# A change to a kernel

A Trainium2 kernel in raw Bass. Each change is traced through the code before it is run; then its result is given, and at the end why.

## The inputs

From the reference program:

~~~python
D_MODEL = 2048
BATCH = 1
SEQ = 256
DEPTH = 2
CHUNK = 64
LN_EPS = 1e-5
ALPHA = (2 * DEPTH) ** 0.25
BETA = (8 * DEPTH) ** -0.25
N_EVEN = (DEPTH + 1) // 2
N_ODD = DEPTH // 2
CONV_CH = D_MODEL // 2
CONV_WIDTH = 31
HGRN_HEADS = 8
HGRN_DK = 128
HGRN_DV = (D_MODEL // 2) // HGRN_HEADS
HGRN_KDIM = HGRN_HEADS * HGRN_DK
HGRN_VDIM = HGRN_HEADS * HGRN_DV
FOX_HEADS = 8
FOX_DH = 128
FOX_WIDTH = FOX_HEADS * FOX_DH
FOX_QBLOCK = 128
CA_HEADS = 8
CA_DH = 128
CA_WIDTH = CA_HEADS * CA_DH
CA_LEFT_CHUNKS = 8
CA_BAND = (CA_LEFT_CHUNKS + 1) * CHUNK
REL_CLIP = 256
REL_TABLE = (CHUNK - 1) + REL_CLIP + 1
D_FF = 4 * D_MODEL
EVEN_IN = 2 * CONV_CH + 2 * HGRN_KDIM + 2 * HGRN_VDIM
ODD_IN = 3 * FOX_WIDTH + FOX_HEADS + 3 * CA_WIDTH
kernel_name = 'hybrid_conv_hgrn2_fox_chunkattn_trunk'
_drawn_inputs = setup_inputs
def setup_inputs(seed: int = 0) -> dict:
    key = jax.random.key(seed)
    ks = jax.random.split(key, 19)
    f32 = jnp.float32
    def nrm(k, shape, scale):
        return scale * jax.random.normal(k, shape, f32)
    return {
        'x': nrm(ks[0], (BATCH, SEQ, D_MODEL), 1.0),
        'ev_w_in': nrm(ks[1], (N_EVEN, D_MODEL, EVEN_IN), D_MODEL ** -0.5),
        'ev_conv_w': nrm(ks[2], (N_EVEN, CONV_WIDTH, CONV_CH), CONV_WIDTH ** -0.5),
        'ev_conv_b': nrm(ks[3], (N_EVEN, CONV_CH), 0.02),
        'ev_conv_ln_g': 1.0 + nrm(ks[4], (N_EVEN, CONV_CH), 0.1),
        'ev_conv_ln_b': nrm(ks[5], (N_EVEN, CONV_CH), 0.02),
        'hgrn_lb_logits': nrm(ks[6], (N_EVEN + 1, HGRN_KDIM), 0.1),
        'ev_gnorm_g': 1.0 + nrm(ks[7], (N_EVEN, HGRN_VDIM), 0.1),
        'ev_w_out': nrm(ks[8], (N_EVEN, CONV_CH + HGRN_VDIM, D_MODEL), (CONV_CH + HGRN_VDIM) ** -0.5 * BETA),
        'od_w_in': nrm(ks[9], (N_ODD, D_MODEL, ODD_IN), D_MODEL ** -0.5),
        'fox_b_f': 3.0 + nrm(ks[10], (N_ODD, FOX_HEADS), 0.5),
        'rel_bias': nrm(ks[11], (N_ODD, CA_HEADS, REL_TABLE), 0.5),
        'od_w_out': nrm(ks[12], (N_ODD, FOX_WIDTH + CA_WIDTH, D_MODEL), (FOX_WIDTH + CA_WIDTH) ** -0.5 * BETA),
        'ln_mix_g': 1.0 + nrm(ks[13], (DEPTH, D_MODEL), 0.1),
        'ln_mix_b': nrm(ks[14], (DEPTH, D_MODEL), 0.02),
        'mlp_w1': nrm(ks[15], (DEPTH, D_MODEL, D_FF), D_MODEL ** -0.5),
        'mlp_w2': nrm(ks[16], (DEPTH, D_FF, D_MODEL), D_FF ** -0.5 * BETA),
        'ln_mlp_g': 1.0 + nrm(ks[17], (DEPTH, D_MODEL), 0.1),
        'ln_mlp_b': nrm(ks[18], (DEPTH, D_MODEL), 0.02),
    }
def setup_inputs(seed=0):
    import zlib
    import numpy as np
    out = dict(_drawn_inputs(seed))
    spreads = {}
    factors = {'ev_conv_b': 8.0,
     'ev_conv_ln_g': 3.05,
     'ev_conv_ln_b': 8.0,
     'hgrn_lb_logits': 8.0,
     'ev_gnorm_g': 3.743,
     'fox_b_f': 36.92,
     'rel_bias': 3.23}
    for name, (base, spread) in spreads.items():
        noise = np.random.default_rng([zlib.crc32(name.encode()), seed]).standard_normal(out[name].shape)
        drawn = base * np.exp(spread * noise) if base else spread * noise
        out[name] = jnp.asarray(drawn.astype(out[name].dtype))
    for name, factor in factors.items():
        out[name] = (out[name] * factor).astype(out[name].dtype)
    return out
~~~

## The kernel

This version passes the check below. Parts that the changes do not touch are left out, as marked.

~~~python
from contextlib import ExitStack
import concourse.bass as bass
from concourse import mybir
F32, F32R, I8 = mybir.dt.float32, mybir.dt.float32r, mybir.dt.int8
ACT, ALU, AX = mybir.ActivationFunctionType, mybir.AluOpType, mybir.AxisListType
D = 2048
S = 256
P = 128
RT = S // P
KT = D // P
N = 512
CK = 2
CPT = KT // CK
# ... lines 14 to 17 left out
HEADS, DH = 8, 128
HG = 4
KDIM = HEADS * DH
REL_TABLE = 320
CHUNK = 64
D_FF = 4 * D
FB = D_FF // D
SCALE = float(DH) ** -0.5
NEG = -3.0e38
LEVELS = 7
F_MIN = 2.0 ** -63
F_COL, Q_COL, I_COL, G_COL = 2 * CONV_CH + KDIM, 2 * CONV_CH, 2 * CONV_CH + 2 * KDIM, 2 * CONV_CH + 3 * KDIM
EVEN_TILES = [CONV_CH, 0, F_COL, Q_COL, CONV_CH + N, N, I_COL, G_COL,
              F_COL + N, Q_COL + N, G_COL + N, I_COL + N]
FOX_F = 3 * KDIM
# ... lines 33 to 38 stand in the diff
        return 4 + (s % 4 == 0)
    if s <= LEVEL_SLOT[0] + 20:
        return 2
    return (5 if s < 68 else 3) + s % 2
EVEN_OUT = [[8, 9, 10, 11], list(range(8)), [12, 13, 14, 15]]
ODD_OUT = [list(range(4)), list(range(4, 12)), list(range(12, 16))]
PART_CHUNKS = [len(part) // CK for part in EVEN_OUT]
PARTS = len(PART_CHUNKS)
NT = D // N
IN_SLOTS = 12 * CPT
PART_SLOT = [IN_SLOTS + NT * sum(PART_CHUNKS[:q]) for q in range(PARTS)]
LAYER_SLOTS = IN_SLOTS + NT * KT // CK
MLP_SLOTS = FB * 2 * NT * CPT
LAYER_TILES, MLP_TILES = 12 + PARTS * NT, FB * 2 * NT
# ... lines 53 to 57 left out
RING = 4
DEEP = 2 * RING
C_GAP = 48
def c_lo_tiles(c_lo, k0, n):
    assert k0 == KT - 1 or k0 + n < KT
    start = k0 * S + (C_GAP if k0 == KT - 1 else 0)
    return c_lo[:, start:start + n * S].rearrange("p (k t) -> p k t", k=n)
def c_lo_runs(k0, n):
    return [(k0, n - 1), (KT - 1, 1)] if k0 + n == KT else [(k0, n)]
# ... lines 67 to 84 left out
    for layer in range(DEPTH):
# ... lines 86 to 101 left out
def trunk(nc, x, ev_w_in, ev_conv_w, ev_conv_b, ev_conv_ln_g, ev_conv_ln_b, hgrn_lb_logits, ev_gnorm_g, ev_w_out,
          od_w_in, fox_b_f, rel_bias, od_w_out, ln_mix_g, ln_mix_b, mlp_w1, mlp_w2, ln_mlp_g, ln_mlp_b, out):
    w_in, w_out = [ev_w_in[0], od_w_in[0]], [ev_w_out[0], od_w_out[0]]
    with ExitStack() as ctx:
# ... lines 106 to 113 left out
        x_hi = sb("x_hi", [P, KT, S], F32R)
        x_lo = sb("x_lo", [P, KT, S], F32R)
        before_c = sb("before_c", [P, 16], F32)
        c_hi = sb("c_hi", [P, KT, S], F32R)
        c_lo = sb("c_lo", [P, KT * S + C_GAP], F32R)
# ... lines 119 to 124 left out
        scr = sb("scr", [P, 14800], F32)
# ... lines 126 to 135 left out
        h_turned = [u.rearrange("p r n -> p (r n)").rearrange("p (m t) -> p m t", m=4) for u in urow]
# ... lines 137 to 168 left out
        Fc = cut(RT * HEADS)
# ... lines 170 to 173 left out
        rel = cut(HEADS * S).rearrange("p (h j) -> p h j", h=HEADS)
        sel = cut(HEADS * P).rearrange("p (h c) -> p h c", h=HEADS)
        ones = cut(S)
        tri = cut(S)
        WF = KT * HEADS + P - HEADS
        wf = cut(WF)
# ... lines 180 to 184 left out
        factor = sb("factor", [P, FB], F32)
        wf_hi = sb("wf_hi", [P, WF], F32R)
        wf_lo = sb("wf_lo", [P, WF], F32R)
# ... lines 188 to 190 left out
        gemm = [ctx.enter_context(nc.psum_tensor(f"gemm{i}", [P, RT, N], F32)) for i in range(2)]
        pair = [ctx.enter_context(nc.psum_tensor(f"pair{i}", [P, RT * N], F32)) for i in range(2)]
        quad = [p[:, :].rearrange("p (k t) -> p k t", k=4) for p in pair]
# ... lines 194 to 202 left out
        const_loaded, gn_loaded, odd_loaded, lnp_loaded = sem("const_loaded"), sem("gn_loaded"), sem("odd_loaded"), sem("lnp_loaded")
# ... lines 204 to 210 left out
        relu_done, h_row, h_hi, h_ready = sem("relu_done"), sem("h_row"), sem("h_hi"), sem("h_ready")
# ... lines 212 to 222 left out
        wf_hi_ready, wf_ready, z_sum, za_ready = sem("wf_hi_ready"), sem("wf_ready"), sem("z_sum"), sem("za_ready")
# ... lines 224 to 245 left out
        def _(sp):
# ... lines 247 to 251 left out
            for layer in range(DEPTH):
# ... lines 253 to 270 left out
                with sp.Fori(0, FB) as b:
# ... lines 272 to 290 left out
        def _(pool):
            n = [0]
            def link(ins):
                n[0] += 1
                ins.then_inc(pool_link, 1)
                pool.wait_ge(pool_link, n[0])
            def row(dst, src, width, s):
                pool.dma_start(dst, src.rearrange("(o n) -> o n", o=1).broadcast_to([P, width])).then_inc(s, 16)
            def ln_params(which):
                g, b = [(ln_mix_g[0], ln_mix_b[0]), (ln_mlp_g[0], ln_mlp_b[0]),
                        (ln_mix_g[1], ln_mix_b[1]), (ln_mlp_g[1], ln_mlp_b[1])][which]
                row(lnp[:, 0, :], g, D, lnp_loaded)
                row(lnp[:, 1, :], b, D, lnp_loaded)
            def odd_constants():
                pool.dma_start(wf[:, 0:KT * HEADS].rearrange("p (k h) -> p k h", k=KT),
                               od_w_in[0, :, FOX_F:FOX_F + HEADS].rearrange("(k p) h -> p k h", p=P)).then_inc(odd_loaded, 16)
                pool.dma_start(bf[0:HEADS, :], fox_b_f.rearrange("o h -> h o")).then_inc(odd_loaded, 16)
                for lo in range(2):
                    j0 = CHUNK if lo == 0 else 0
                    base = rel_bias[0, 0:1, lo * CHUNK - CHUNK + j0:lo * CHUNK - CHUNK + j0 + 1]
                    pool.dma_start(rel[lo * CHUNK:(lo + 1) * CHUNK, :, j0:S],
                                   bass.AP(base.tensor, base.offset, [[1, CHUNK], [REL_TABLE, HEADS], [1, S - j0]])
                                   ).then_inc(odd_loaded, 16)
                pool.memset(rel[0:CHUNK, :, 0:CHUNK], NEG)
                pool.memset(wf[:, KT * HEADS:], 0.0)
                pool.memset(ones, 1.0)
                link(pool.memset(sel, 0.0))
                link(pool.memset(tri, 0.0))
                pool.affine_select(out=sel, in_=sel, compare_op=ALU.not_equal, fill=1.0, base=0,
                                   pattern=[[-1, HEADS], [0, P]], channel_multiplier=1).then_inc(odd_consts, 1)
                pool.affine_select(out=tri[:, P:S], in_=tri[:, P:S], compare_op=ALU.is_ge, fill=NEG, base=0,
                                   pattern=[[-1, P]], channel_multiplier=1).then_inc(odd_consts, 1)
            def inverse_root(which):
                for r in range(RT):
                    pool.wait_ge(var_ready, 2 + RT * (which - 1) + r + 1)
                    pool.tensor_tensor(rstd[:, r, :], mv[:, r, 1:2], mhalf[:, 0:1], ALU.pow).then_inc(rstd_ready, 1)
            link(pool.memset(ident[:, :], 0.0))
            pool.affine_select(out=ident[:, :], in_=ident[:, :], compare_op=ALU.not_equal, fill=1.0, base=0,
                               pattern=[[-1, P]], channel_multiplier=1).then_inc(consts, 1)
            link(pool.memset(imask[:, :], 0))
            link(pool.affine_select(out=imask[:, :], in_=imask[:, :], compare_op=ALU.not_equal, fill=1.0, base=0,
                                    pattern=[[-1, P]], channel_multiplier=1))
            link(pool.memset(masks[:, :, :], 1))
            for lv in range(LEVELS):
                h = CHUNK >> lv
                m = masks[:, lv, :].rearrange("p (g r) -> p g r", r=h)
                link(pool.affine_select(out=m, in_=m, compare_op=ALU.is_ge, fill=0.0, base=0,
                                        pattern=[[-2 * h, CHUNK // h], [0, h]], channel_multiplier=1))
                link(pool.affine_select(out=m, in_=m, compare_op=ALU.is_ge, fill=0.0, base=h - 1,
                                        pattern=[[2 * h, CHUNK // h], [0, h]], channel_multiplier=-1))
            link(pool.memset(rstm[:, :], 1.0))
            link(pool.memset(rstm[:, :].rearrange("p (g t) -> p g t", t=P)[:, :, 0:1], 0.0))
# ... lines 343 to 348 left out
            link(pool.memset(A, 0.0))
# ... lines 350 to 358 left out
            def channel_sum(src, half):
# ... lines 360 to 363 left out
                link(pool.tensor_tensor(a, four[:, 0:2, :], four[:, 2:4, :], ALU.add))
# ... lines 365 to 384 left out
            for which in range(1, 4):
# ... lines 386 to 388 left out
                else:
                    pool.wait_ge(h_row, FB * NT * (which // 2) + 2 * NT)
# ... lines 391 to 396 left out
        def _(act):
            at = [0]
            n = [0]
            def link(ins):
                n[0] += 1
                ins.then_inc(act_link, 1)
                act.wait_ge(act_link, n[0])
            def split(s):
# ... lines 405 to 407 left out
                act.activation(hi_of_chunk(s), raw[:, s % RING], ACT.Copy).then_inc(hi_ready, 1)
# ... lines 409 to 415 left out
            def hi_of(p, name, dst, done):
                act.wait_ge(pair_full[p], USE[p][name] + 1)
                act.activation(dst, quad[p][:, 0:dst.shape[1], :], ACT.Copy).then_inc(done, 1)
            def x_piece_hi(which, i):
                k0, n_ = FIRST[i]
                hi_of(i % 2, ("x", which, i), x_hi[:, k0:k0 + n_, :], xt_hi)
            def row_hi(which, n):
# ... lines 423 to 425 left out
                act.activation(x_hi[:, k0:k0 + n_, r * P:(r + 1) * P], row_quad(n)[:, 0:n_, :], ACT.Copy
# ... lines 427 to 447 left out
            def forget(half, s0, i):
# ... lines 449 to 461 left out
                link(ins)
# ... lines 463 to 484 left out
            def out_rows(half):
# ... lines 486 to 488 left out
                act.activation(orow, pair[1][:, :], ACT.Copy).then_inc(o_row, 1)
# ... lines 490 to 500 left out
            def group_hi(name, k0):
                hi_of(0, name, c_hi[:, k0:k0 + 4, :], cat_hi)
# ... lines 503 to 508 left out
            for s in range(38, SLOT_MLP[0]):
# ... lines 510 to 514 left out
                    k = s - base - 1
                    if k >= 0 and k % 2 == 0 and k <= 2 * LEVELS:
                        exps(half, k // 2)
                if s == 43:
                    act.wait_ge(pad_ready, 1)
                    evac(0, 4, urow[0], ACT.Sigmoid, gate_ready)
                if s == 59:
                    evac(0, 6, vrow, ACT.Copy, row_ready)
                if s == LEVEL_SLOT[0] + 26:
# ... lines 524 to 530 stand in the diff
                    evac(0, 10, G.rearrange("p (r n) -> p r n", r=RT), ACT.Silu, g_silu)
                if s == 94:
                    for half in range(2):
                        four = slice(4 * half, 4 * half + 4)
                        act.wait_ge(cen_ready, half + 1)
                        act.activation(csq[:, four, :], cv[:, four, :], ACT.Square).then_inc(csq_ready, 1)
                if s == 99:
                    act.wait_ge(cvar_ready, 1)
                    link(act.activation(crs, cvar, ACT.Ln))
                    act.activation(crs, crs, ACT.Exp, scale=-0.5).then_inc(croot_ready, 1)
                if s == 99:
                    act.wait_ge(pair_full[1], USE[1]["level", 0, 9] + 1)
                    evac(0, 11, vrow, ACT.Copy, row_ready)
                if s in (102, 104):
# ... lines 545 to 552 left out
                    act.activation(c_hi[:, four, :], csq[:, four, :], ACT.Copy).then_inc(cat_hi, 1)
                for half in range(2):
                    if s == LEVEL_SLOT[half] + 26 + 2 * (1 - half):
                        norm_rows(half)
                if s == LEVEL_SLOT[1] + 24:
                    out_rows(1)
                if s == OUT_SLOT[1]:
                    upto(s + RING - 1)
                    group_hi("O1", 12)
# ... lines 562 to 571 stand in the diff
                        if not (by_rows and i < 2):
                            act.wait_ge(h_ready, b * NT + (layer * FB * NT + i - 1))
                        act.activation(urow[i % 2], gemm[t % 2][:, :, :], ACT.Relu).then_inc(relu_done, 1)
                        act.wait_ge(relu_done, b * NT + (layer * FB * NT + i + 1))
                        act.activation(urow[i % 2], urow[i % 2], ACT.Square).then_inc(h_row, 1)
                        if not (by_rows and i == 0):
                            act.wait_ge(h_row, b * NT + (layer * FB * NT + i + 1))
                            act.activation(c_hi[:, 4 * i:4 * i + 4, :], h_turned[i % 2], ACT.Copy).then_inc(h_hi, 1)
                    if c in splits:
                        act.wait_ge(raw_full[s % RING], b * (16 * 2 * NT * CPT // RING) + 16 * (s // RING + 1))
                        act.wait_ge(chunk_used, b * (2 * NT * CPT) + (s - DEEP + 1))
                        act.activation(hi_of_chunk(s), raw[:, s % RING], ACT.Copy).then_inc(hi_ready, 1)
            def mlp(layer):
                base, tbase = SLOT_MLP[layer], TILE_MLP[layer]
                for i in range(2 * NT):
                    mlp_tile(base, tbase, layer, 0, i, True, splits=range(CPT) if i else range(RING, CPT),
                             relu_at=CPT - 1 if i else CPT - 2)
                with act.Fori(1, FB - 1) as b:
                    for i in range(2 * NT):
                        mlp_tile(base, tbase, layer, b, i, False)
                for i in range(2 * NT):
                    mlp_tile(base, tbase, layer, FB - 1, i, False,
                             splits=range(CPT if i < 2 * NT - 1 else RING if layer == 0 else 0))
# ... lines 595 to 604 stand in the diff
                if g:
                    group_hi(("out", g - 1), 4 * (g - 1))
                upto(s0 + 11)
                evac(1, 3 * g, vrow, ACT.Copy, row_ready)
                if g == 0:
                    upto(s0 + 12)
                    act.wait_ge(za_ready, 1)
                    link(act.activation(za[0:HEADS, :], za[0:HEADS, :], ACT.Exp, scale=-1.0))
                    act.activation(za[0:HEADS, :], za[0:HEADS, :], ACT.Ln, bias=1.0).then_inc(zl_ready, 1)
                upto(s0 + 19)
                evac(1, 3 * g + 1, qT.rearrange("p h t -> p (h t)").rearrange("p (r n) -> p r n", r=RT), ACT.Copy, qk_ready)
                upto(s0 + 27)
                evac(1, 3 * g + 2, kT.rearrange("p h t -> p (h t)").rearrange("p (r n) -> p r n", r=RT), ACT.Copy, qk_ready)
# ... lines 618 to 629 left out
                act.activation(pT[:, 0:HG * S], pair[0][:, :], ACT.Copy).then_inc(pT_act, 1)
# ... lines 631 to 641 left out
        def _(dve):
# ... lines 643 to 648 left out
            def link(ins):
                dve.wait_ge(dve_link, mark(ins))
            def split(s):
# ... lines 652 to 655 left out
                dve.tensor_tensor(lo_of_chunk(s), raw[:, s % RING], hi_of_chunk(s).bitcast(F32), ALU.subtract
# ... lines 657 to 662 left out
            def c_lo_from(src, k0, n):
                for k, n_ in c_lo_runs(k0, n):
                    ins = dve.tensor_tensor(c_lo_tiles(c_lo, k, n_), src[:, k - k0:k - k0 + n_, :],
                                            c_hi[:, k:k + n_, :].bitcast(F32), ALU.subtract)
                return ins
            def lo_of(p, hi, lo, hi_sem, value, ready):
                dve.wait_ge(hi_sem, value)
                dve.tensor_tensor(lo, quad[p][:, 0:lo.shape[1], :], hi.bitcast(F32), ALU.subtract).then_inc(ready, 1)
            def add_row(layer, part, j, r, with_stats=True):
# ... lines 672 to 674 left out
                if r == 0:
                    dve.wait_ge(rows_done, NT * ((PARTS + FB) * layer + part) + j + 1)
# ... lines 677 to 686 left out
            def row_stats(layer, j, r):
                dve.wait_ge((x_sum0, x_sum)[r], NT * ((PARTS + FB) * layer + PARTS - 1) + j + 1)
# ... lines 689 to 708 left out
            def centre(r, k0, n_):
                cols = slice(k0 * P, (k0 + n_) * P)
                return mark(dve.scalar_tensor_tensor(out=X[:, r, cols], in0=X[:, r, cols], scalar=mv[:, r, 0:1],
                                                     in1=lnp[:, 0, cols], op0=ALU.subtract, op1=ALU.mult))
# ... lines 713 to 719 left out
            def row_lo(which, n):
# ... lines 721 to 724 left out
                dve.tensor_tensor(x_lo[:, k0:k0 + n_, rows], row_quad(n)[:, 0:n_, :],
                                  x_hi[:, k0:k0 + n_, rows].bitcast(F32), ALU.subtract).then_inc(xt_ready, 1)
# ... lines 727 to 799 left out
            link(dve.tensor_tensor(lb, lbl[:, 0, :], lbl[:, 1, :], ALU.max))
            k = mark(dve.tensor_tensor(lbl[:, 0, :], lbl[:, 0, :], lb, ALU.subtract))
            dve.tensor_tensor(lbl[:, 1, :], lbl[:, 1, :], lb, ALU.subtract).then_inc(lb_exp, 1)
            upto(13)
            dve.wait_ge(lb_exp, 2)
            link(dve.tensor_tensor(lb, lbl[:, 0, :], lbl[:, 1, :], ALU.add))
            link(dve.reciprocal(oml, lb))
            link(dve.tensor_tensor(lb, lbl[:, 0, :], oml, ALU.mult))
# ... lines 808 to 815 left out
            def diff(half, k):
# ... lines 817 to 824 left out
                dve.tensor_tensor(Dm.rearrange("p (g t) -> p g t", t=2 * h), Lv, mid, ALU.subtract
# ... lines 826 to 855 left out
            def gates(half):
# ... lines 857 to 859 left out
                link(dve.tensor_tensor(gv, gv, gn[:, half * N:(half + 1) * N].unsqueeze(1).broadcast_to([P, RT, N]),
# ... lines 861 to 867 left out
            def group_lo(k0, value):
                dve.wait_ge(cat_hi, value)
                c_lo_from(quad[0], k0, 4).then_inc(cat_ready, 1)
# ... lines 871 to 901 left out
            def gated(i, half):
                dve.wait_ge(gate_ready, half + 1)
                tile_done(dve, 0, i)
                dve.tensor_tensor(hpad[half][:, :, CONV_W - 1:], turned[(TILE0[0] + i) % 2], h_turned[0], ALU.mult
                                  ).then_inc(pad_ready, 1)
            for s in range(14, SLOT_MLP[0]):
# ... lines 908 to 918 left out
                    gated(1, 0)
                if s == 29:
                    forget(0, FORGET_SLOT[0])
                if s == 51:
                    gated(5, 1)
                if s == 65:
                    mean_square(0)
                if s == 67:
# ... lines 927 to 933 stand in the diff
                if s == MEAN_SLOT + 3:
                    dve.wait_ge(pair_full[0], USE[0]["mean"] + 1)
                    for four in (slice(0, 4), slice(4, 8)):
                        dve.tensor_tensor(cv[:, four, :], cv[:, four, :],
                                          pair[0][:, 0:S].unsqueeze(1).broadcast_to([P, 4, S]), ALU.subtract
                                          ).then_inc(cen_ready, 1)
                if s == VAR_SLOT + 3:
                    dve.wait_ge(pair_full[0], USE[0]["variance"] + 1)
                    dve.tensor_scalar(cvar, pair[0][:, 0:S], EPS, None, ALU.add).then_inc(cvar_ready, 1)
                if s == VAR_SLOT + 6:
                    dve.wait_ge(croot_ready, 1)
                    link(dve.tensor_tensor(cvar, cvar, crs, ALU.mult))
                    link(dve.tensor_tensor(cvar, cvar, crs, ALU.mult))
                    link(dve.tensor_scalar(cvar, cvar, -0.5, 1.5, ALU.mult, ALU.add))
                    link(dve.tensor_tensor(crs, crs, cvar, ALU.mult))
# ... lines 949 to 953 left out
                if s in (103, 105):
# ... lines 955 to 957 left out
                    c_lo_from(csq[:, four, :], 4 * half, 4).then_inc(cat_ready, 1)
# ... lines 959 to 978 left out
            def add_block(layer, b, j, r):
                i = NT + j
                t, done = TILE_MLP[layer] + i, (x_sum0, x_sum)[r]
                if r == 0:
                    dve.wait_ge(rows_done, b * NT + (NT * ((PARTS + FB) * layer + PARTS) + j + 1))
                else:
                    dve.wait_ge(chunk_used, b * (2 * NT * CPT) + (SLOT_MLP[layer] + (i + 1) * CPT))
                Xj = X[:, r, j * N:(j + 1) * N]
                dve.scalar_tensor_tensor(out=Xj, in0=Xj, scalar=factor[:, bass.ds(b, 1)], in1=gemm[t % 2][:, r, :],
                                         op0=ALU.mult, op1=ALU.add).then_inc(done, 1)
            def add_last(layer, j, r):
                add_block(layer, FB - 1, j, r)
                dve.wait_ge((x_sum0, x_sum)[r], (FB - 1) * NT + (x_sums[0] + j + 1))
                tile_stats(j, r)
# ... lines 993 to 1003 stand in the diff
                        else:
                            add_block(layer, b, i - NT, int(c > RING))
                    if c < split_before:
                        continue
                    dve.wait_ge(hi_ready, b * (2 * NT * CPT) + (s + 1))
                    dve.wait_ge(raw_full[s % RING], b * (16 * 2 * NT * CPT // RING) + 16 * (s // RING + 1))
                    dve.wait_ge(chunk_used, b * (2 * NT * CPT) + (s - DEEP + 1))
                    dve.tensor_tensor(lo_of_chunk(s), raw[:, s % RING], hi_of_chunk(s).bitcast(F32), ALU.subtract
                                      ).then_inc(lo_ready, 1)
            def mlp(layer):
                for i in range(2 * NT):
                    mlp_tile(layer, 0, i, by_rows=True, split_before=0 if i else RING)
                with dve.Fori(1, FB - 1) as b:
                    for i in range(2 * NT):
                        mlp_tile(layer, b, i)
                for i in range(2 * NT - 1):
                    mlp_tile(layer, FB - 1, i, last=True)
                at[0] = SLOT_MLP[layer] + MLP_SLOTS
                def first_rows():
# ... lines 1023 to 1028 stand in the diff
                    last_norm(first_rows, second_rows, RT * NT - 1)
                x_sums[0] += NT * FB
# ... lines 1031 to 1038 stand in the diff
                    width = (q + 1) * P
                    for h in range(HG):
                        o_ = fbias[:, q * HG * P + h * width:q * HG * P + (h + 1) * width]
                        ins = dve.scalar_tensor_tensor(out=o_, in0=tri[:, S - width:S],
                                                       scalar=Fc[:, q * HEADS + HG * g + h:q * HEADS + HG * g + h + 1],
                                                       in1=quad[1][:, h, 0:width], op0=ALU.add, op1=ALU.subtract)
                        ins.then_inc(fb_ready, 1)
            def softmax_in(g):
                dve.wait_ge(pair_full[0], USE[0]["scores", g] + 1)
# ... lines 1048 to 1050 left out
                for q in range(RT):
# ... lines 1052 to 1064 left out
                    link(dve.tensor_reduce(mx[:, q * HG:(q + 1) * HG], o_, AX.X, ALU.max))
                dve.tensor_scalar(mx, mx, -1.0, None, ALU.mult).then_inc(max_ready, 1)
            def softmax_out(g):
                dve.wait_ge(prob_exp, g + 1)
                link(dve.reciprocal(rs, sums))
# ... lines 1070 to 1075 left out
            for g in range(4):
# ... lines 1077 to 1080 left out
                if g == 0:
                    upto(s0 + 12)
                    dve.wait_ge(pair_full[1], USE[1]["logits"] + 1)
                    dve.tensor_scalar(zf[0:HEADS, :], pair[1][0:HEADS, 0:S], bf[0:HEADS, :], None, ALU.add
                                      ).then_inc(z_sum, 1)
                    dve.wait_ge(z_sum, 1)
                    dve.scalar_tensor_tensor(out=za[0:HEADS, :], in0=zf[0:HEADS, :], scalar=-1.0, in1=zf[0:HEADS, :],
# ... lines 1088 to 1090 left out
                    link(dve.scalar_tensor_tensor(out=ls[0:HEADS, :], in0=zf[0:HEADS, :], scalar=0.0,
                                                  in1=za[0:HEADS, :], op0=ALU.min, op1=ALU.subtract))
                    dve.tensor_tensor_scan(Ft[0:HEADS, :], ones[0:HEADS, :], ls[0:HEADS, :], 0.0, ALU.mult, ALU.add
# ... lines 1094 to 1096 left out
                    dve.tensor_copy(Fc, pair[1][:, 0:RT * HEADS]).then_inc(Fc_ready, 1)
# ... lines 1098 to 1115 left out
        def _(pe):
            def products(acc, hi, lo, r, k, s, c, begin, end):
                rows = slice(r * P, (r + 1) * P)
                high, low = hi_of_chunk(s)[:, c, :], lo_of_chunk(s)[:, c, :]
                pe.matmul(acc[:, r, :], hi(k + c)[:, rows], high, start=begin, stop=False)
                pe.matmul(acc[:, r, :], hi(k + c)[:, rows], low, start=False, stop=False)
                return pe.matmul(acc[:, r, :], lo(k + c)[:, rows], high, start=False, stop=end)
            def chunk_rows(acc, act_, r, k, s, first, last, halfway=None):
                for c in range(CK):
                    if c and halfway:
                        halfway()
                    ins = products(acc, act_[0], act_[1], r, k, s, c, first and c == 0, last and c == CK - 1)
# ... lines 1128 to 1131 left out
            def turned_chunk(acc, act_, k, s, first, last):
                hi, lo = act_
                for c in range(CK):
                    begin, end = first and c == 0, last and c == CK - 1
                    for m in range(4):
                        cols = slice(m * P, (m + 1) * P)
                        high, low = hi_of_chunk(s)[:, c, cols], lo_of_chunk(s)[:, c, cols]
                        pe.matmul(acc[:, m, :], high, hi(k + c), start=begin and m % 2 == 0, stop=False,
                                  skip_group_check=True)
                        pe.matmul(acc[:, m, :], high, lo(k + c), start=False, stop=False, skip_group_check=True)
                        ins = pe.matmul(acc[:, m, :], low, hi(k + c), start=False, stop=end and m % 2 == 1,
                                        skip_group_check=True)
                ins.then_inc(chunk_used, 1)
            def chunk(acc, act_, k, s, first, last):
                pe.wait_ge(lo_ready, s + 1)
                for r in range(RT):
                    chunk_rows(acc, act_, r, k, s, first, last)
            tile_out = [[(gate_ready, 1), (pad_ready, 1), (sig_ready, 1), (q_ready, 1), (gate_ready, 2), (pad_ready, 2),
                         (row_ready, 1), (g_silu, 1), (sig_ready, 2), (q_ready, 2), (g_silu, 2), (row_ready, 2)] +
                        [(x_sum, j + 1) for j in range(PARTS * NT)],
                        [out_ for g in range(4) for out_ in ((row_ready, 3 + g), (qk_ready, 2 * g + 1), (qk_ready, 2 * g + 2))] +
                        [(x_sum, (PARTS + FB) * NT + j + 1) for j in range(PARTS * NT)]]
            read_out = [
                {"O0": (cat_ready, 1), "mean": (cen_ready, 2), "variance": (cvar_ready, 1), "O1": (cat_ready, 4)},
                {"params": (params_ready, 1), "logits": (z_sum, 1), "F rows": (Fc_ready, 1)},
            ]
            for p in range(2):
                for which in range(4):
# ... lines 1160 to 1166 stand in the diff
                read_out[1].update({("scores", g): (scores_read, 2 * g + 2), ("probs", g): (pT_dve, g + 1)})
            for half in range(2):
                read_out[1]["F", half] = (fb_ready, RT * HG * (half + 1))
                for k in range(9):
                    read_out[1]["level", half, k] = (scores_in, 9 * half + k + 1)
                read_out[1]["level", half, 9] = (o_row, half + 1)
            pair_out = [[read_out[p][name] for name in USE[p]] for p in range(2)]
            def acquire(layer, i):
                if i >= 2:
                    pe.wait_ge(*tile_out[layer][i - 2])
                elif layer:
                    pe.wait_ge(x_sum, (PARTS + FB) * NT - 1 + i)
# ... lines 1179 to 1183 left out
            def transposes(p, name, src, count=4):
                pair_free(p, name)
                for c in range(count):
                    for r in range(RT):
                        ins = pe.transpose(quad[p][:, c, r * P:(r + 1) * P], src[:, r, c * P:(c + 1) * P], ident[:, :])
                ins.then_inc(pair_full[p], 1)
            def x_piece(i):
                k0, n_ = FIRST[i]
                pair_free(i % 2, ("x", 0, i))
                for r in range(RT):
                    pe.wait_ge(x_loaded[LOAD_OF[i]], 16)
                    for c in range(n_):
                        ins = pe.transpose(quad[i % 2][:, c, r * P:(r + 1) * P], X[:, r, (k0 + c) * P:(k0 + c + 1) * P],
# ... lines 1197 to 1201 left out
            def early_chunk(acc, s):
# ... lines 1203 to 1210 left out
                for c in range(CK):
                    for m in range(4):
                        high = hi_of_chunk(s)[:, c, m * P:(m + 1) * P]
                        pe.matmul(acc[:, m, :], high, x_hi[:, CK * s + c, :], start=s == 0 and c == 0 and m % 2 == 0,
                                  stop=False, skip_group_check=True)
                        pe.matmul(acc[:, m, :], high, x_lo[:, CK * s + c, :], start=False, stop=False,
# ... lines 1217 to 1220 left out
                for c in range(CK):
                    for m in range(4):
                        ins = pe.matmul(acc[:, m, :], lo_of_chunk(s)[:, c, m * P:(m + 1) * P], x_hi[:, CK * s + c, :],
# ... lines 1224 to 1229 left out
            def row_piece(which, n):
                r, i = ORDER[n]
                k0, n_ = PIECES[i]
                pair_free(n % 2, ("x", which, n))
                pe.wait_ge(normed, NO * (which - 1) + n + 1)
                for c in range(n_):
                    ins = pe.transpose(row_quad(n)[:, c, :], X[:, r, (k0 + c) * P:(k0 + c + 1) * P], ident[:, :])
                ins.then_inc(pair_full[n % 2], 1)
# ... lines 1238 to 1244 stand in the diff
                            before_rows(r)
                        for c in range(RING * half, RING * (half + 1)):
                            for n in IN_FRONT.get((r, c), []):
                                row_piece(which, n)
# ... lines 1249 to 1254 stand in the diff
            X_ = (lambda k: x_hi[:, k, :], lambda k: x_lo[:, k, :])
            C_ = (lambda k: c_hi[:, k, :], lambda k: c_lo_tiles(c_lo, k, 1)[:, 0, :])
            at = [0, 0]
            def level(half, k):
                pair_free(1, ("level", half, k))
                if k < 8:
                    pe.wait_ge(z_ready, 8 * half + k + 1)
                if k < LEVELS:
# ... lines 1263 to 1288 left out
                    pe.matmul(o_, axv[:, h, :], vrow[:, 0, cols], start=True, stop=False)
                    ins = pe.matmul(o_, av[:, h, 1, :], vrow[:, 1, cols], start=False, stop=True)
                ins.then_inc(pair_full[1], 1)
            def behind_even(s):
                if s == 7:
                    pe.wait_ge(const_loaded, 16 * 5)
                    pair_free(1, "params")
                    for c in range(8):
                        pe.transpose(pair[1][:, 32 * c:32 * c + CONV_W], cw_rows[0:CONV_W, c * P:(c + 1) * P],
# ... lines 1298 to 1304 stand in the diff
                    k = s - base - 1
                    if 0 <= k <= 16 and k % 2 == 0:
                        level(half, k // 2)
                if s == 60:
                    outputs(0, 1)
                if s == LEVEL_SLOT[1] + 20:
                    outputs(1, 2)
                if s in (MEAN_SLOT, VAR_SLOT):
                    name = "mean" if s == MEAN_SLOT else "variance"
# ... lines 1314 to 1321 left out
            def forget_logits():
                pe.wait_ge(wf_ready, 1)
                pair_free(1, "logits")
                o_ = pair[1][:, 0:S]
                for k in range(KT):
                    cols = slice(k * HEADS, k * HEADS + P)
                    pe.matmul(o_, wf_hi[:, cols], x_hi[:, k, :], start=(k == 0), stop=False)
                    pe.matmul(o_, wf_hi[:, cols], x_lo[:, k, :], start=False, stop=False)
                    ins = pe.matmul(o_, wf_lo[:, cols], x_hi[:, k, :], start=False, stop=(k == KT - 1))
                ins.then_inc(pair_full[1], 1)
            def forget_rows():
                pe.wait_ge(F_ready, 1)
                pair_free(1, "F rows")
                for r in range(RT):
                    ins = pe.transpose(pair[1][:, r * HEADS:(r + 1) * HEADS], Ft[0:HEADS, r * P:(r + 1) * P],
                                       ident[0:HEADS, 0:HEADS])
                ins.then_inc(pair_full[1], 1)
            def forget_columns(g):
                pe.wait_ge(odd_consts, 2)
                pair_free(1, ("F", g))
                for h in range(HG):
                    ins = pe.matmul(quad[1][:, h, :], sel[0:HEADS, HG * g + h, :], Ft[0:HEADS, :], start=True, stop=True)
                ins.then_inc(pair_full[1], 1)
            def scores(g):
# ... lines 1346 to 1351 left out
                for h in range(HG):
                    ins = pe.matmul(quad[1][:, h, :], qT[:, h, P:S], kT[:, h, :], start=True, stop=True)
                ins.then_inc(pair_full[1], 1)
            def probs(g):
# ... lines 1356 to 1359 left out
                for h in range(HG):
                    pe.transpose(quad[0][:, h, 0:P], sm[:, h * P:(h + 1) * P], ident[:, :])
                    ins = pe.transpose(quad[0][:, h, P:S], p1[:, h, 0:P], ident[:, :])
# ... lines 1363 to 1366 left out
            def attend(g):
# ... lines 1368 to 1373 left out
                for h in range(HG):
                    cols = slice(h * DH, (h + 1) * DH)
                    pe.matmul(quad[0][:, h, :], vrow[:, 0, cols], a[:, h, :], start=True, stop=False,
                              skip_group_check=True)
                    ins = pe.matmul(quad[0][:, h, P:S], vrow[:, 1, cols], b[:, h, :], start=False, stop=True,
                                    skip_group_check=True)
                ins.then_inc(pair_full[0], 1)
            def behind_odd(s):
                for g in range(4):
                    r = s - 24 * g
                    if r == 9 and g == 1:
                        forget_columns(1)
                    if r == 24:
                        scores(g)
                    if r == (29 if g < 3 else 32):
# ... lines 1389 to 1396 stand in the diff
                    forget_columns(0)
            pe.wait_ge(consts, 1)
            groups = [{8: 1, 0: 2, 4: 3, 12: 4}, {0: 5, 4: 6, 8: 7, 12: 8}]
            for layer in range(DEPTH):
                behind = (behind_even, behind_odd)[layer]
                s0 = SLOT0[layer]
                for i in range(12):
# ... lines 1404 to 1410 stand in the diff
                                first_tile(c)
                            if i == 0 and c < EARLY:
                                early_chunk(acc, c)
                            elif i in TURNED[layer]:
                                pe.wait_ge(lo_ready, s + c + 1)
                                turned_chunk(acc, X_, CK * c, s + c, c == 0, c == CPT - 1)
                            else:
                                chunk(acc, X_, CK * c, s + c, c == 0, c == CPT - 1)
                            behind(s + c - s0)
                    at[0], at[1] = s + CPT, t + 1
                for p, part in enumerate((EVEN_OUT, ODD_OUT)[layer]):
                    n_ = len(part) // CK
                    for j in range(NT if p < PARTS - 1 else NT - 2):
                        s, t = at
                        acc = acquire(layer, t - TILE0[layer])
                        for i, k in enumerate(part[::CK]):
                            if j == 0 and k in groups[layer]:
                                pe.wait_ge(cat_ready, groups[layer][k])
                            chunk(acc, C_, k, s + i, i == 0, i == n_ - 1)
# ... lines 1430 to 1434 left out
                for r in range(RT):
                    for j in range(2):
                        pe.wait_ge((x_sum0, x_sum)[r], (PARTS + FB) * NT * layer + PARTS * NT - NT + j + 1)
                        acc = gemm[(t + j) % 2]
                        for i, k in enumerate(part[::CK]):
# ... lines 1440 to 1442 left out
                            chunk_rows(acc, C_, r, k, s + n_ * j + i, i == 0, i == n_ - 1,
# ... lines 1444 to 1447 left out
                def first_hidden():
                    pe.wait_ge(h_row, layer * FB * NT + 1)
                    pair_free(0, ("h", layer))
                    for cc in range(4):
                        for r in range(RT):
                            ins = pe.transpose(quad[0][:, cc, r * P:(r + 1) * P], urow[0][:, r, cc * P:(cc + 1) * P],
                                               ident[:, :])
                    ins.then_inc(pair_full[0], 1)
                def mlp_tile(b, i, first_block=False, last_block=False):
                    t = tbase + i
                    acc = gemm[t % 2]
                    summed = PARTS * NT * (layer + 1) + FB * NT * layer - NT * (i < 2)
                    if first_block and i == 0:
                        tile_behind_norm(2 * layer + 1, acc, base,
                                         lambda r: pe.wait_ge((x_sum0, x_sum)[r], PARTS * NT * (layer + 1) + FB * NT * layer - 1))
                        return
                    j = (i - 2) % (2 * NT)
                    if j < NT:
                        pe.wait_ge(relu_done, b * NT + (layer * FB * NT + j + 1))
                    else:
                        pe.wait_ge(x_sum, b * NT + (summed + j - NT + 1))
                    if i < NT:
                        for c in range(CPT):
# ... lines 1471 to 1477 stand in the diff
                    for half in range(CPT // length):
                        for r in range(RT):
                            for c in range(length * half, length * (half + 1)):
# ... lines 1481 to 1487 stand in the diff
                                           halfway=(lambda: row_piece(2, 0)) if final else None)
                for i in range(2 * NT):
                    mlp_tile(0, i, first_block=True)
                for b in range(1, FB):
                    for i in range(2 * NT):
                        mlp_tile(b, i, last_block=b == FB - 1)
                at[0], at[1] = base + MLP_SLOTS, tbase + MLP_TILES
_INS = ["x", "ev_w_in", "ev_conv_w", "ev_conv_b", "ev_conv_ln_g", "ev_conv_ln_b", "hgrn_lb_logits", "ev_gnorm_g",
# ... lines 1496 to 1511 left out
~~~

## The check

Each version is built for the chip and then run in the instruction-level simulator with its race detector on. The run must end, and the outputs must be finite and agree with the reference within bounds. A version can fail by a data race, a semaphore race, a deadlock, NaN or inf, wrong values, a read of memory that it has not written, or a refusal by the build. The simulator fills memory that was never written with NaN and refuses most reads of bytes that still belong to an earlier tile. The race detector takes semaphore waits and drains, with what follows from them, as order. Queue order serves between TensorE's matmuls and transposes, except in the row-tile case below; on another engine it does not order a compute instruction's write after an earlier compute instruction's read, whatever the distance. It also counts as data races, when nothing orders them, two engines on one PSUM bank and 32-partition quadrant, reads included; two matmuls from different row tiles of one tiling mode into one bank and quadrant; and two Pool instructions in which different Q7 cores both read or both write the same 16 partitions, the cores being counted from each operand's start partition. A wait on an engine's compute instruction covers its earlier compute instructions. Most reads of SBUF or PSUM bytes last written under another tensor's name are refused, padding included.

## Change 1, to the kernel above

~~~diff
--- before.py
+++ after.py
@@ -33,6 +33,7 @@
 ODD_TILES = [base + third * KDIM for base in (0, N, FOX_F + HEADS, FOX_F + HEADS + N) for third in (2, 0, 1)]
 TURNED = [{0, 1, 2, 3, 4, 5, 8, 9}, {i for i in range(12) if i % 3}]
 FORGET_SLOT, LEVEL_SLOT, OUT_SLOT = (16, 64), (39, 90), (71, 120)
+O0_SLOT = 80
 MEAN_SLOT, VAR_SLOT = 90, 95
 def taps_behind(s):
     if s < LEVEL_SLOT[0]:
@@ -524,7 +525,7 @@
                     out_rows(0)
                 if s == 67:
                     evac(0, 7, G.rearrange("p (r n) -> p r n", r=RT), ACT.Silu, g_silu)
-                if s == 71:
+                if s == O0_SLOT + 3:
                     group_hi("O0", 8)
                 if s == 91:
                     act.wait_ge(o_ready, 1)
@@ -562,10 +563,10 @@
             upto(SLOT_MLP[0] + RING - 1)
             def mlp_tile(base, tbase, layer, b, i, by_rows, splits=range(CPT), relu_at=CPT - 1):
                 first = base + i * CPT + DEEP
-                if by_rows and i == 1:
-                    hi_of(0, ("h", layer), c_hi[:, 0:4, :], h_hi)
                 for c in range(CPT):
                     s = first + c
+                    if by_rows and i == 2 and c == CPT - 2:
+                        hi_of(0, ("h", layer), c_hi[:, 0:4, :], h_hi)
                     if i < NT and c == relu_at:
                         t = tbase + i
                         act.wait_ge(chunk_used, b * (2 * NT * CPT) + (base + (i + 1) * CPT))
@@ -595,10 +596,10 @@
                 at[0] = base + MLP_SLOTS + RING
             layer_norm(1, SLOT_MLP[0], RING)
             mlp(0)
+            act.wait_ge(odd_loaded, 16 * 4)
+            act.activation(wf_hi[:, :], wf, ACT.Copy).then_inc(wf_hi_ready, 1)
             layer_norm(2, SLOT0[1], 0)
             o = SLOT0[1]
-            act.wait_ge(odd_loaded, 16 * 4)
-            act.activation(wf_hi[:, :], wf, ACT.Copy).then_inc(wf_hi_ready, 1)
             for g in range(4):
                 s0 = o + 24 * g
                 upto(s0 + 10 if g else s0 + 3)
@@ -927,7 +928,7 @@
                     gates(0)
                 if s == 68:
                     gate_out(0)
-                if s == 71:
+                if s == O0_SLOT + 4:
                     group_lo(8, 1)
                 if s == 77:
                     forget(1, FORGET_SLOT[1])
@@ -993,11 +994,14 @@
             def mlp_tile(layer, b, i, by_rows=False, last=False, split_before=0):
                 base = SLOT_MLP[layer]
                 first = base + i * CPT + DEEP
-                if 1 <= i <= NT:
-                    dve.wait_ge(h_hi, b * NT + (layer * NT * FB + i))
-                    c_lo_from(quad[0] if by_rows and i == 1 else h_turned[(i - 1) % 2], 4 * (i - 1), 4).then_inc(h_ready, 1)
+                if 1 <= i <= NT and not (by_rows and i == 1):
+                    dve.wait_ge(h_hi, b * NT + (layer * NT * FB + (1 if by_rows and i == 2 else i)))
+                    c_lo_from(h_turned[(i - 1) % 2], 4 * (i - 1), 4).then_inc(h_ready, 1)
                 for c in range(CPT):
                     s = first + c
+                    if by_rows and i == 2 and c == CPT - 1:
+                        dve.wait_ge(h_hi, layer * NT * FB + 2)
+                        c_lo_from(quad[0], 0, 4).then_inc(h_ready, 1)
                     if i >= NT and c in (RING, CPT - 1):
                         if last:
                             add_last(layer, i - NT, int(c > RING))
@@ -1023,6 +1027,8 @@
                     add_last(layer, NT - 1, 0)
                 second_rows = [lambda: None, lambda: None, lambda: add_last(layer, NT - 1, 1)]
                 if layer == 0:
+                    dve.wait_ge(wf_hi_ready, 1)
+                    dve.tensor_tensor(wf_lo[:, :], wf, wf_hi[:, :].bitcast(F32), ALU.subtract).then_inc(wf_ready, 1)
                     upto(SLOT0[1] + RING - 1)
                     layer_norm(2, SLOT0[1], first_rows, second_rows, RT * NT - 1, 0)
                 else:
@@ -1031,8 +1037,6 @@
             mix_norm(0)
             mlp(0)
             o = SLOT0[1]
-            dve.wait_ge(wf_hi_ready, 1)
-            dve.tensor_tensor(wf_lo[:, :], wf, wf_hi[:, :].bitcast(F32), ALU.subtract).then_inc(wf_ready, 1)
             def forget_bias(g):
                 dve.wait_ge(pair_full[1], USE[1]["F", g] + 1)
                 for q in range(RT):
@@ -1160,7 +1164,7 @@
                     for name in pieces(which, p):
                         read_out[p][name] = (xt_ready, (NP + NO * (which - 1) if which else 0) + name[2] + 1)
             for layer in range(DEPTH):
-                read_out[0]["h", layer] = (h_ready, FB * NT * layer + 1)
+                read_out[0]["h", layer] = (h_ready, FB * NT * layer + 2)
             for g in range(4):
                 read_out[0].update({("scores", g): (scores_read, 2 * g + 1), ("probs", g): (pT_act, g + 1),
                                     ("out", g): (cat_ready, 5 + g)})
@@ -1238,7 +1242,7 @@
             IN_FRONT = {(0, 0): [1], (0, 1): [2], (1, 0): [4], (1, 1): [5], (1, 2): [6], (0, 7): [8]}
             HALFWAY = {(0, 3): 3, (1, 3): 7, (1, 4): 9}
             NEEDS = {(r, c): ORDER.index((r, (0, 1, 2, 2, 3, 3, 4, 4)[c])) for r in range(RT) for c in range(CPT)}
-            def tile_behind_norm(which, acc, s0, before_rows):
+            def tile_behind_norm(which, acc, s0, before_rows, before_last=lambda: None):
                 for half in range(CPT // RING):
                     for r in range(RT):
                         if half == 0:
@@ -1249,6 +1253,8 @@
                             pe.wait_ge(xt_ready, NP + NO * (which - 1) + NEEDS[r, c] + 1)
                             if r == 0:
                                 pe.wait_ge(lo_ready, s0 + c + 1)
+                            if (r, c) == (RT - 1, CPT - 1):
+                                before_last()
                             n = HALFWAY.get((r, c))
                             chunk_rows(acc, X_, r, CK * c, s0 + c, c == 0, c == CPT - 1,
                                        halfway=(lambda n=n: row_piece(which, n)) if n else None)
@@ -1298,7 +1304,7 @@
                                      ident[0:CONV_W, 0:CONV_W])
                     pe.transpose(pair[1][:, 8 * 32:8 * 32 + 40], small_rows[0:40, :], ident[0:40, 0:40]
                                  ).then_inc(pair_full[1], 1)
-                if s == 67:
+                if s == O0_SLOT:
                     pe.wait_ge(o_ready, 1)
                     transposes(0, "O0", orow.rearrange("p (r n) -> p r n", r=RT))
                 for half, base in enumerate(LEVEL_SLOT):
@@ -1389,8 +1395,6 @@
                         probs(g)
                     if r == (30 if g < 3 else 35):
                         attend(g)
-                if s == 8:
-                    forget_logits()
                 if s == 12:
                     forget_rows()
                 if s == 14:
@@ -1404,7 +1408,7 @@
                     s, t = at
                     acc = acquire(layer, i)
                     if layer == 1 and i == 0:
-                        tile_behind_norm(2, acc, s, lambda r: None)
+                        tile_behind_norm(2, acc, s, lambda r: None, forget_logits)
                     else:
                         for c in range(CPT):
                             if i == 0 and c >= EARLY:
@@ -1471,7 +1475,7 @@
                             s = base + i * CPT + c
                             pe.wait_ge(lo_ready, b * (2 * NT * CPT) + (s + 1))
                             turned_chunk(turned[t % 2], X_, CK * c, s, c == 0, c == CPT - 1)
-                            if first_block and i == 1 and c == RING - 1:
+                            if first_block and i == 2 and c == 5:
                                 first_hidden()
                         return
                     length = CPT if layer == DEPTH - 1 and last_block and i == 2 * NT - 1 else RING
@@ -1481,7 +1485,8 @@
                                 s = base + i * CPT + c
                                 if r == 0:
                                     if i == NT and c % 2 == 0:
-                                        pe.wait_ge(h_ready, b * NT + (layer * FB * NT + c // 2 + 1))
+                                        n = 2 if first_block and c == 0 else c // 2 + 1
+                                        pe.wait_ge(h_ready, b * NT + (layer * FB * NT + n))
                                     pe.wait_ge(lo_ready, b * (2 * NT * CPT) + (s + 1))
                                 final = layer == 0 and last_block and i == 2 * NT - 1 and r == RT - 1 and c == CPT - 1
                                 chunk_rows(acc, C_, r, CK * c, s, c == 0, c == CPT - 1,
~~~

### Trace

**Step 1. Hunks, in order.**
- Constant `O0_SLOT = 80` is added.
- Act: `group_hi("O0", 8)` moves from slot 71 to 83 (reads pair[0], writes c_hi 8..11, cat_hi).
- Act `mlp_tile`: `hi_of(("h", layer))` moves from the start of tile 1 to tile 2, c == 6 (pair[0], c_hi 0..3, h_hi).
- Act: the `wf_hi` copy moves from after `layer_norm(2)` to before it (wf, wf_hi, wf_hi_ready).
- DVE: `group_lo(8, 1)` moves from slot 71 to 84 (c_lo 8..11, cat_ready).
- DVE `mlp_tile`: the c_lo of k 0..3 moves to tile 2, c == 7; h_hi and h_ready are renumbered.
- DVE: the `wf_lo` subtraction moves before `layer_norm(2)` (wf_ready).
- PE: `read_out[0]["h", layer]` rises by one.
- PE: `tile_behind_norm` gains `before_last`; O0 transposes go from slot 67 to 80; `forget_logits` goes from slot 8 to before the last chunk of the first odd tile; `first_hidden` goes from (i 1, c 3) to (i 2, c 5); the h_ready wait for c 0 becomes 2.

**Step 2. O0 move.** PE issues the transposes at slot 80 after `pe.wait_ge(o_ready, 1)`. DVE reaches `gate_out(0)` at its slot 68, so o_ready comes first. Act at 83 waits pair_full[0]; DVE at 84 waits cat_hi 1. The next named uses of pair[0] are "mean" at 90 and "variance" at 95, freed through `"O0": (cat_ready, 1)`. The first output part begins with k = 8 at slot 96, waiting `groups[0][8] = 1`. The counts stay in order, since Act's other cat_hi increments are at 102 and later. `orow` is next written by `out_rows(1)` at 114, after Act's own wait on the O0 transposes. Whether another buffer shares bytes with `orow` between 67 and 80 is in left-out lines. On the printed lines this closes.

**Step 3. h_hi and h_ready numbering, layer 0, block 0.** Act: tile 0 gives h_row 1 and no h_hi. Tile 1 copies h_turned[1] to c_hi 4..7, so h_hi = 1. Tile 2 at c 6 makes h_hi = 2 from quad[0]; at c 7 it makes 3. Tile 3 makes 4.
DVE: tile 1 does nothing. Tile 2 waits h_hi 1, takes h_turned[1], h_ready = 1; at c 7 it waits h_hi 2, takes quad[0], h_ready = 2. Tile 3 waits 3 and takes h_turned[0]; tile 4 waits 4 and takes h_turned[1]. Both totals remain 4 per block, so later blocks and layer 1 keep their bases.

**Step 4. Does Act overwrite urow[0] while PE still transposes it?** Tile 2's Relu writes urow[0] and waits `h_ready >= 1`, which now stands for tile 1 rather than tile 0. Yet at c 6 Act has already executed `act.wait_ge(pair_full[p], ...)` for "h", which the last transpose increments. The Relu comes at c 7, behind that wait, so the write is ordered. Tile 3's Relu waits h_ready 2, which covers DVE's read of urow[1]. Act's read of it is covered too, since DVE waited on h_hi.

**Step 5. Deadlock there?** At c 6 Act has split through base+29. PE needs only base+21 before `first_hidden`. DVE at c 7 has produced lows through base+30. PE at i == NT waits 2 (c 0), 2 (c 2), 3 (c 4), 4 (c 6), matching k 0..3, 4..7, 8..11, 12..15. pair[0]'s next writer waits h_ready base + 2, the quad read. It progresses, and the bank accesses are ordered.

**Step 6. forget_logits inside the first odd tile.** It runs at (r 1, c 7) after the xt_ready wait for `NEEDS[1, 7]`, piece (1, 4), the last in sequence, so all x_hi and x_lo are ready. The last row pieces are n = 8 at (0, 7) and 9 at (1, 4), both earlier. Its output lies in pair[1], while the open group is in a gemm tensor, another bank, so `start=True` clears nothing of that group. The last columns are 120..247 of WF = 248. "F rows" still waits z_sum. This is sound if wf_hi and wf_lo are.

**Step 7. wf: is there a cycle?** Act copies after `mlp(0)`, whose last splits need chunks 0..3 of tile 7. DVE has made all 64 chunks' lows after its tile 6, so PE can run tile 7. Act gets through, raises wf_hi_ready, and DVE continues to the norm. A hang would need Pool to start the odd loads after `inverse_root(2)`; the call site of `odd_constants` is left out.

**Step 8. Who writes every byte of wf before the copy?** `act.activation(wf_hi[:, :], wf, ACT.Copy)` reads all 248 columns. Columns 0..127 come from a Pool-queue DMA counted by odd_loaded. Columns 128..247 come from `pool.memset(wf[:, KT * HEADS:], 0.0)`, which carries no semaphore of its own. It is issued after all four DMAs, so `act.wait_ge(odd_loaded, 16 * 4)` does not cover it: those increments come from transfers started before the memset. Act needs some later Pool instruction's semaphore.

**Step 9. What ordered it before, and does that remain?** Before, the copy stood behind `layer_norm(2)`. That chain includes Pool's rstd_ready from `inverse_root(2)`, then DVE's normed rows, PE's transposes and Act's pair_full waits. A wait on Pool's later instruction covers the memset. Now the copy stands ahead of that chain. The printed Act waits in `mlp(0)` are raw_full, chunk_used, h_ready, relu_done, h_row and pair_full; none is raised by Pool. DVE in `mlp(0)` before `wf_lo` waits on rows_done, chunk_used, x_sum0, x_sum, h_hi, hi_ready and raw_full, and then wf_hi_ready, which adds nothing from Pool.
The remaining order is `inverse_root(1)`, effective only if `odd_constants` is issued before it. These constants live in `scr` cuts, as even-layer scratch appears to. The Pool loop has a natural point after `pool.wait_ge(h_row, ... 2 * NT)` with which == 1, inside `mlp(0)`, behind `inverse_root(1)`. The call line is not printed, so this stays likely rather than certain.

**Step 10. Weighing.** The slot shift, the reordered hidden tile and the early logits close. The riskiest new access is Act's read of wf's zero columns, followed by DVE's read of the same bytes. Its only printed wait does not cover the memset that writes them, and the norm chain that supplied the order now comes later. If Pool issues the constants after `inverse_root(1)`, the detector should report a write and a read with no order between them. If it issues them earlier, the version should pass. A hang is the least likely of the three. The forecast is a data race.

Verdict before the run: it fails with a data race (chance of passing: 36 in 100).

### Result

The version failed with a data race.

~~~text
RaceCondition: Single-core race (core 0)
READ(scr) without proper synchronization with prior op WRITE(scr) which is Pool instruction #62, but this READ is only synchronized with Pool instructions through #54.
Prior Instruction I-1094 :  PL Memset out=[dt.float32@scr_set+14504:[[14800, 128], [1, 120]]] mode=Const constant=0 
Current Instruction I-2566 : ACT Activation wait:S[odd_loaded]>=64 out=[dt.float32r@wf_hi_set:[[248, 128], [1, 248]]] in=[dt.float32@scr_set+14376:[[14800, 128], [1, 248]], 0, 1, 0] func=ActivationFunctionType.Copy  update:S[wf_hi_ready]++1
~~~

## Trying a fix

Step 8 found this fault. The write at scr_set+14504, Pool #62, is the memset of `wf`'s last 120 columns; the 248-column read starts at 14376, 128 earlier. `odd_loaded` >= 64 counts only the DMAs, so Act knows Pool only through #54.

~~~diff
--- before.py
+++ after.py
@@ -598,4 +598,5 @@
             mlp(0)
             act.wait_ge(odd_loaded, 16 * 4)
+            act.wait_ge(odd_consts, 2)
             act.activation(wf_hi[:, :], wf, ACT.Copy).then_inc(wf_hi_ready, 1)
             layer_norm(2, SLOT0[1], 0)
~~~

Both `odd_consts` increments come from Pool instructions behind the memset, so the wait for 2 covers it. DVE's read of `wf` inherits the order through `wf_hi_ready`. Pool waits only on its own links between the DMAs and the second increment, so no cycle appears in the printed lines. The total of 2 is what `forget_columns` already awaits. The remaining risk is a second fault among the moved transposes, the early logits or buffers shared in left-out lines. Chance of passing: 85 in 100.

The patched version passed the check.

The pass confirms that the wait for `odd_consts` >= 2 orders the copy behind the memset, and DVE's read through `wf_hi_ready`; the patched version was not run on a chip. It cures the fault and undoes none of the change. The first increment already follows the memset, so the copy now also waits for the `tri` select, slightly more order than needed. No run tested a hunk alone.

## Why change 1 failed

The deciding rule, that a wait covers only what precedes the increments it counts, comes from the code and the message. Before the change, the copy stood behind `layer_norm(2)`, whose chain likely led back to a later Pool instruction through `rstd_ready`.

On a chip the order is missing too: the Trainium skill's architecture page says engines synchronize only through semaphores. A stale read would spoil `wf_hi` and `wf_lo` columns that `forget_logits` multiplies, though only into output rows past the first `HEADS`, which DVE does not read (not run).

The trace in hindsight. Steps 8 and 9 decided it, and both hold. Step 9 left one doubt, whether `odd_constants` is issued before `inverse_root(1)`, because the call line is left out; the message settles what matters, since the Pool instructions known to Act end before the memset. Step 7's doubt about a hang is settled by the patched version, which ran to the end with the copy still ahead of `layer_norm(2)`. Step 2 rested on left-out lines for the bytes of `orow`; the patched version keeps that move and passed.

To carry over. When a read is moved ahead of a wait chain, list every writer of every byte it reads and check that the waits left in front, with what follows from them, cover each one; a DMA's count does not cover a memset issued after that DMA.
